# A change to a kernel

A Trainium2 kernel in Tile. Each change is traced through the code before it is run; then its result is given, and at the end why.

## The inputs

From the reference program:

~~~python
D_MODEL = 1024
BATCH = 1
SEQ = 256
DEPTH = 2
GRID_W = 64
CTX_LEN = 256
EPS = 1e-6
N_MOD = 6
SSD_HEADS = 16
SSD_HEAD_DIM = 64
SSD_INNER = SSD_HEADS * SSD_HEAD_DIM
SSD_GROUPS = 4
SSD_STATE = 128
SSD_CONV = 5
SSD_CHUNK = 128
SSD_BC = SSD_GROUPS * SSD_STATE
SSD_CONV_DIM = SSD_INNER + 2 * SSD_BC
SSD_STATE_COLS = SSD_CONV_DIM + 2 * SSD_HEADS
CF_CH = 1024
CF_KERNEL = 31
AB_IN = SSD_INNER + SSD_STATE_COLS + 2 * CF_CH
AB_OUT = SSD_INNER + CF_CH
HG_HEADS = 8
HG_DK = 128
HG_DV = D_MODEL // HG_HEADS
HG_KEY = HG_HEADS * HG_DK
HG_VAL = HG_HEADS * HG_DV
HG_CHUNK = 64
HG_IN = HG_KEY + 2 * HG_VAL + 2 * HG_KEY
N_EXPERTS = 16
N_EXPERT_GROUPS = 4
EXPERTS_PER_GROUP = N_EXPERTS // N_EXPERT_GROUPS
TOP_K = 2
D_EXPERT = 512
N_EVEN = (DEPTH + 1) // 2
N_ODD = DEPTH // 2
kernel_name = "hybrid_ssd_conformer_hgrn2_moe_dit"
~~~

The reference program's inputs, by name, type and shape:

~~~text
x: float32 [1, 256, 1024]
c: float32 [1, 1024]
ctx: float32 [1, 256, 1024]
c_ctx: float32 [1024]
mod_w: float32 [2, 1024, 6144]
mod_b: float32 [2, 6144]
norm_mix_g: float32 [2, 1024]
norm_ffn_g: float32 [2, 1024]
router_w: float32 [1024, 16]
router_b: float32 [16]
moe_w_gate: float32 [2, 16, 1024, 512]
moe_w_up: float32 [2, 16, 1024, 512]
moe_w_down: float32 [2, 16, 512, 1024]
ab_w_in: float32 [1, 1024, 5152]
ssd_conv_w: float32 [1, 5, 2048]
ssd_conv_b: float32 [1, 2048]
ssd_dt_bias: float32 [1, 2, 16]
ssd_a_log: float32 [1, 2, 16]
ssd_d: float32 [1, 16]
ssd_norm_g: float32 [1, 1024]
cf_dw_w: float32 [1, 31, 1024]
cf_dw_b: float32 [1, 1024]
cf_ln_g: float32 [1, 1024]
cf_ln_b: float32 [1, 1024]
ab_w_out: float32 [1, 2048, 1024]
hg_w_in: float32 [1, 1024, 5120]
hg_lb: float32 [2, 1024]
hg_norm_g: float32 [1, 128]
hg_w_out: float32 [1, 1024, 1024]
final_norm_g: float32 [1024]
~~~

## The kernel

This version passes the check below. Parts that the changes do not touch are left out, as marked.

~~~python
from contextlib import ExitStack
import concourse.bass as bass
import concourse.tile as tile
from concourse import mybir
F32 = mybir.dt.float32
BF16 = mybir.dt.bfloat16
F32R = mybir.dt.float32r
I32 = mybir.dt.int32
AF = mybir.ActivationFunctionType
ALU = mybir.AluOpType
AX = mybir.AxisListType
PSUM = bass.MemoryType.PSUM
DRAM = bass.MemoryType.DRAM
D = 1024
EPS = 1e-6
NH = 16
HP = 64
NEXP = 16
def bc(ap, shape):
    return ap.to_broadcast(shape)
# ... lines 21 to 25 left out
        self.tiles = {}
        self.loaded = 0
        self.rings = []
        self.held = False
# ... lines 30 to 34 left out
    def ring(self, tiles, last=None):
        self.rings.append((list(tiles), len(self.plan) if last is None else self.index[last] + 1))
        self.fill()
    def hold(self, held, fence=None):
        self.held, self.fence = held, fence
        self.fill()
    def until(self, key=None, fence=None):
        self.limit = 1 << 30 if key is None else self.index[key] + 1
        self.fence = fence
        self.fill()
# ... lines 45 to 62 left out
    def get(self, key):
        return self.tiles[key][0]
    def done(self, key):
        _, r, t = self.tiles.pop(key)
        r.append(t)
        self.fill()
def build(tc, I, out, dbg=None, stop=None, marks=None):
    nc = tc.nc
    ctx = ExitStack()
    def mark(label):
        if marks is not None:
            marks.append((label, int(nc.get_next_instruction_name()[2:])))
    PE, DV, SC, GP, SY = nc.tensor, nc.vector, nc.scalar, nc.gpsimd, nc.sync
# ... lines 76 to 79 left out
    def mm(o, l, r, start=True, stop=True):
        PE.matmul(o, l, r, start=start, stop=stop, skip_group_check=True)
    const = ctx.enter_context(tc.tile_pool(name="const", bufs=1))
    ringp = ctx.enter_context(tc.tile_pool(name="ringp", bufs=1))
    wp = ctx.enter_context(tc.tile_pool(name="wp", bufs=2))
    dram = ctx.enter_context(tc.tile_pool(name="dram", bufs=1, space=DRAM))
# ... lines 86 to 88 left out
    def ps_accn(i):
        return ps.tile([128, 512], F32, name=f"acc{i}", tag=f"acc{i}", bufs=1)
    def ps_acc():
        nacc[0] += 1
        return ps_accn(nacc[0] % 4)
    def ps_tr():
        return ps.tile([128, 512], F32, name="tr", tag="tr", bufs=2)
    def ps_y(shape=(128, 512)):
        return ps.tile(list(shape), F32, name="y", tag="y", bufs=2)
    live, pend = [], []
# ... lines 99 to 123 left out
        def done(self):
            self.free = True
# ... lines 126 to 159 left out
    TMP = Slots((lambda: wp.tile([128, 512], F32, name="tmp", tag="tmp", bufs=2), 2))
    S = Stream(nc)
# ... lines 162 to 168 left out
        for kh in range(2):
# ... lines 170 to 206 left out
        for hf in range(2):
# ... lines 208 to 212 left out
    moe_last = [("d", l, NEXP - 1, 1) for l in range(2)]
    def plan_hb(b):
        for kh in range(2):
            S.add(("hb", b, kh), rows(hw_in, 512 * kh, 4, 512 * b, 512))
    for hb in range(2):
# ... lines 218 to 225 left out
    for kh in range(2):
        plan_mod(1, 10 + kh)
        for hf in range(2):
            S.add(("ho", hf, kh), rows(hw_out, 512 * kh, 4, 512 * hf, 512))
    plan_moe(1)
    wbase = ctx.enter_context(tc.tile_pool(name="wbase", bufs=1))
    stack_m = ExitStack()
    mid = stack_m.enter_context(tc.tile_pool(name="mid", bufs=1))
# ... lines 234 to 242 left out
    S.ring([ringp.tile([128, 2048], F32, name=f"wring{i}") for i in range(3)])
# ... lines 244 to 251 left out
    def load_rows(name, ap, eng):
        n = ap.shape[0]
        where[name] = pos[0]
        o = 0
        while o < n:
            g, r = divmod(pos[0], 128)
            m = min(n - o, 128 - r)
            eng.dma_start(prow[r:r + m, g, :], ap[o:o + m])
            o += m
            pos[0] += m
    def chunks(ap):
        if len(ap.shape) == 1:
            return ap.rearrange("(k p) -> k p", p=128)
        return ap.rearrange("l (k p) -> (l k) p", p=128)
    jp = tmpc.tile([128, 128], I32, name="jp")
    GP.iota(jp, pattern=[[1, 128]], base=0, channel_multiplier=-1)
# ... lines 268 to 270 left out
    load_rows("cf_w", chunks(I["cf_dw_w"][0]), GP)
    load_rows("cf_b", chunks(I["cf_dw_b"][0]), GP)
    load_rows("cf_lng", chunks(I["cf_ln_g"][0]), GP)
    load_rows("cf_lnb", chunks(I["cf_ln_b"][0]), GP)
    load_rows("sc_w", chunks(I["ssd_conv_w"][0]), GP)
# ... lines 276 to 281 stand in the diff
    dtb = const.tile([32, 1], F32, name="dtb")
    GP.dma_start(dtb, I["ssd_dt_bias"][0].rearrange("d (h o) -> (d h) o", o=1))
    def bcast_load(name, ap, n, eng=GP):
        t = const.tile([128, n], F32, name=name)
        eng.dma_start(t, bass.AP(tensor=ap.tensor, offset=ap.offset, ap=[[0, 128], [1, n]]))
# ... lines 287 to 295 left out
        DV.tensor_scalar(t, jp, 0.0, None, op0=op)
        return t
    ident = mask("ident", ALU.is_equal)
# ... lines 299 to 319 left out
    def par(name, i=0, n=1):
        o = where[name] + i
        return pcolf[:, o:o + n]
    modc = [const.tile([128, 48, 2], F32, name=f"modc{l}") for l in range(2)]
# ... lines 324 to 336 left out
        acc = ps_acc()
        for kh in range(2):
# ... lines 339 to 348 left out
    def mod_gain(dst, l, v, gname, k0=0, n=8):
# ... lines 350 to 352 left out
        for _ in row_bcast_steps(dst, col):
            pass
    def row_bcast_steps(dst, col):
        for hf in range(2):
# ... lines 357 to 367 left out
    class Pieces:
        def __init__(self):
            self.lst, self.ready, self.n, self.pos, self.held, self.bufs = [], {}, 0, 0, [], []
        def buffers(self, units, end=None):
            self.bufs.append(([(u[:, 0:1024], u[:, 1024:2048]) for u in units], end))
        def ahead(self):
            while self.n < len(self.lst):
                f = self.lst[self.n]
                r = next((r for r, end in self.bufs if r and (end is None or self.n < end)), None)
                key = getattr(f, "key", None)
# ... lines 378 to 386 left out
        def next(self, keep=False):
            if not keep:
                self.release()
            self.ahead()
            v, r, b = self.ready.pop(self.pos)
            self.pos += 1
            self.held.append((r, b))
# ... lines 394 to 400 stand in the diff
            if w.shape[1] == 8:
                v = w[:, :, 128 * i:128 * i + 128]
# ... lines 403 to 408 left out
        f.key = key
        return f
    mark("norm")
    def unit(pool, name, dt=F32):
        return pool.tile([128, 2048], dt, name=name, tag=name, bufs=1)
    def quarter(u, i):
        return u[i // 4][:, 512 * (i % 4):512 * (i % 4) + 512]
    um = [unit(mid, f"um{i}") for i in range(7)]
# ... lines 417 to 422 left out
    for t in range(4):
        ss = const.tile([128, 1], F32, name="ss", tag="ss", bufs=4)
        SC.activation(wp.tile([128, D], BF16, name="sqd", tag="tmp", bufs=2), xld[t], AF.Square, accum_out=ss)
        r = rstd_of(ss, D, "rst")
        DV.tensor_scalar(xld[t], xld[t], r, None, op0=ALU.mult)
# ... lines 428 to 431 left out
    def to_channels(p, k, gain, shift, hi, lo):
        tmp = wp.tile([128, 512], F32, name="tmp", tag="tmp", bufs=2)
# ... lines 434 to 439 left out
    for hf in range(2):
# ... lines 441 to 462 left out
    def cm_gemm(acc, w, hh, hl, n=512, c0=0, step=lambda us: None):
# ... lines 464 to 476 left out
        return bass.AP(tensor=a.tensor, offset=a.offset, ap=[list(a.ap[0]), [79, 4], [1, 64]])
    US = Slots((lambda: eap.tile([128, UL], F32, name="u", tag="u", bufs=NU), NU))
    CA = Slots((lambda: eap.tile([128, 572], F32, name="ca", tag="ca", bufs=2), 2))
    SGS = Slots((lambda: eap.tile([128, 512], F32, name="sg", tag="sg", bufs=2), 2))
# ... lines 481 to 489 left out
        sg = sgs.ap
# ... lines 491 to 525 left out
        acc = ACC.main()
        cm_gemm(acc.ap, next_piece(), hh, hl, step=bg)
        pend.append(lambda: sink(acc))
    mods_done = set()
    def mod_task(l, b, slots=ACC):
        acc = slots.main()
        for kh in range(2):
# ... lines 533 to 571 left out
        for _ in range(3):
# ... lines 573 to 612 left out
        for hf in range(2):
            for kh in range(2):
                lst += [piece(("o", part, hf, kh), i, i == 1) for i in range(2)]
    def moe_pieces(l):
        def down(e):
            return [("d", l, e, hf) for hf in range(2)]
        n0 = len(lst)
        keys = []
        for e in range(NEXP):
            keys += [(n, l, e, kh) for n in "gu" for kh in range(2)] + (down(e - 1) if e else [])
        for key in keys + down(NEXP - 1):
# ... lines 624 to 630 stand in the diff
        lst += blk(4 + hb, (GP if hb else DV, GP)) + blk(6 + hb)
        lst += [piece(("hq", j), i, i == 1) for j in (2 * hb, 2 * hb + 1) for i in range(2)]
# ... lines 633 to 639 stand in the diff
    lbc = const.tile([128, 5, 8], F32, name="lbc")
    def lower_bounds():
        h0, h1 = par("hg_lb", 0, 8), par("hg_lb", 8, 8)
        DV.tensor_tensor(lbc[:, 0], h0, h1, op=ALU.max)
        DV.tensor_tensor(lbc[:, 1], h0, lbc[:, 0], op=ALU.subtract)
# ... lines 645 to 671 left out
        SC.activation(e, e, AF.Exp, scale=-1.0)
        yield
        DV.tensor_scalar(mx, xdt, 0.0, None, op0=ALU.max)
        DV.tensor_scalar(zz, e, 2.0, None, op0=ALU.add)
        DV.reciprocal(zz, zz)
        DV.tensor_tensor(zz, zz, e, op=ALU.mult)
        DV.tensor_tensor(z2, zz, zz, op=ALU.mult)
# ... lines 679 to 682 left out
        DV.scalar_tensor_tensor(rr, rr, 1.0, zz, op0=ALU.add, op1=ALU.mult)
# ... lines 684 to 709 left out
    def stile(name, shape, bufs=1, dt=F32):
        return sp.tile(list(shape), dt, name=name, tag=name, bufs=bufs)
    def heads(x):
        return x.rearrange("p c (b q) -> p (c b) q", q=64)
    def hb(x, d, t, h0=0, n=16):
# ... lines 715 to 717 left out
    XD, SEG, SCS = slots("xd", [128, 4, 64], 8), slots("seg", [128, 4, 128], 2), slots("sc", [128, 4, 128], 4)
# ... lines 719 to 728 left out
        for name, d, t, src in (("b1", 1, 1, None), ("f0", 0, 0, None), ("f1", 0, 1, "f0"), ("b0", 1, 0, "b1"),
                                ("b3", 1, 3, "b0"), ("f2", 0, 2, "f1")):
# ... lines 731 to 795 left out
        sg = yield from SEG.take()
        SC.activation(sg.ap.rearrange("p h l -> p (h l)"), p.ap, AF.Exp)
        p.done()
        while t not in CB:
# ... lines 800 to 887 left out
    og = sto_.enter_context(tc.tile_pool(name="og", bufs=1))
    uo = [unit(og, f"uo{i}", F32R if i < 4 else F32) for i in range(5)]
    oh, ol = ([quarter(uo, 8 * j + c) for c in range(8)] for j in range(2))
# ... lines 891 to 905 left out
        SC.activation(oh[i], sz, AF.Copy, scale=par("ssd_g", i))
# ... lines 907 to 926 left out
        cm_task(lambda acc, i=i: begin(z_gate(i, acc)))
# ... lines 928 to 933 left out
    xp = ctx.enter_context(tc.tile_pool(name="xp", bufs=1, side="right"))
    X = xp.tile([128, 4, D], F32, name="X")
# ... lines 936 to 938 left out
    DV.tensor_reduce(esel, ident.rearrange("p (j i) -> p i j", i=32)[:, 0:16, :], axis=AX.X, op=ALU.add)
    rb2 = xp.tile([128, 2, 16], F32, name="rb2")
    ssq = xp.tile([128, 4, 2], F32, name="ssq")
    rs = xp.tile([128, 4], F32, name="rs")
    epsc = xp.tile([128, 2], F32, name="epsc")
# ... lines 944 to 949 stand in the diff
    LT = Slots()
    LT.kinds = SZ.kinds + YQ.kinds
# ... lines 952 to 958 stand in the diff
        GP.memset(wrg, 0.0)
        for i in sorted(set(streams)):
            DV.tensor_tensor(wrg[:, :, i, 0:16], wr, bc(A4[l][:, :, i:i + 1], [128, 8, 16]), op=ALU.mult)
# ... lines 962 to 970 left out
    def router_pair(X, streams, xg, pr, hf):
        ts, i = (2 * pr, 2 * pr + 1), streams[2 * pr]
        sl, last = slice(512 * hf, 512 * hf + 512), 2 * pr + 2 == len(streams)
# ... lines 974 to 1013 left out
        if hf:
# ... lines 1015 to 1020 left out
            for j, t in enumerate(ts):
                mm(RT["l"].ap[:, 16 * t:16 * t + 16], x.ap[:, 128 * j:128 * j + 128], esel)
            x.done()
            if not last:
# ... lines 1025 to 1031 stand in the diff
        if c < D:
            SC.activation(v[:, c:], v[:, c:], AF.Copy, scale=rs[:, t:t + 1])
# ... lines 1034 to 1040 stand in the diff
    DV.memset(lsel, 0.0)
    for j in range(4):
        DV.memset(lsel[32 * j:32 * j + 1, :], 1.0)
# ... lines 1044 to 1055 left out
        while None in co:
# ... lines 1057 to 1064 left out
        SC.activation(mus.ap, pb.ap, AF.Copy, scale=1.0 / D)
# ... lines 1066 to 1110 left out
    def until(f):
        n = 0
        while not f():
            step()
            n += 1
            assert n < 500
    def tm_block(lhs, nt, sink, parts=1):
        accs, pieces = {}, []
        for s in range(parts):
            ts = range(nt // parts * s, nt // parts * (s + 1))
            accs.update((t, ACC.main()) for t in ts)
            for j in range(4):
# ... lines 1123 to 1135 left out
                if s:
                    P.release(1)
                    P.ahead()
    begin(rows_m2())
    begin(layer_norm())
    for part in (0, 1):
# ... lines 1142 to 1148 stand in the diff
                m = m2r[1 if t < 2 else 0]
                x = OT.now()
                if part:
                    DV.tensor_tensor(x.ap, acc.ap, m[:, sl], op=ALU.mult)
# ... lines 1153 to 1181 left out
    BIG = 1024.0
# ... lines 1183 to 1185 left out
    iot = const.tile([128, 96], F32, name="iot")
    GP.iota(iot, pattern=[[1, 96]], base=1, channel_multiplier=0, allow_small_or_imprecise_dtypes=True)
    tokf = const.tile([128, 2, 4], F32, name="tokf")
    for i in range(2):
        GP.iota(tokf[:, i], pattern=[[256 >> i, 4]], base=-int(BIG), channel_multiplier=2 >> i,
                allow_small_or_imprecise_dtypes=True)
    def beats(dst, v):
        def upper(d):
            DV.tensor_tensor(dst[:, :, d:d + 5 * (3 - d) + 1:5], v[:, :, 0:4 - d], v[:, :, d:4], op=ALU.is_ge)
        def lower(d):
            DV.tensor_tensor(dst[:, :, 4 * d:4 * d + 5 * (3 - d) + 1:5], v[:, :, d:4], v[:, :, 0:4 - d], op=ALU.is_gt)
        for d in (1, 2, 3):
            upper(d)
        for d in (1, 2, 3):
# ... lines 1200 to 1234 stand in the diff
        RT["l"].done()
        for i in sorted(set(streams)):
            t0, n = streams.index(i), streams.count(i)
            DV.tensor_tensor(sco[:, t0:t0 + n], sco[:, t0:t0 + n], bc(rb2[:, i:i + 1], [128, n, 16]), op=ALU.add)
# ... lines 1239 to 1246 left out
        wn, o2, q = (mt(n, [128, nt, 16]) for n in ("wn", "o2", "q"))
        oo = mt("oo", [128, nt, 16], dt=BF16)
        DV.tensor_reduce(gs.rearrange("p t g -> p (t g)"), pr, axis=AX.X, op=ALU.max)
        beats(bt, sel4)
        beats(vb, gs)
        wins_of(wn.rearrange("p t e -> p (t e)"), bt.bitcast(F32))
        wins_of(gw.rearrange("p t g -> p (t g)"), vb)
        DV.tensor_scalar(gw, gw, 3.0, None, op0=ALU.is_equal)
# ... lines 1255 to 1279 stand in the diff
            oh = mt("oneh", [128, nt, CAP], dt=F32R)
            DV.tensor_tensor(oh, bc(iot[:, None, 0:CAP], [128, nt, CAP]), bc(rank, [128, nt, CAP]), op=ALU.is_equal)
            yield
            yield
            p = ps_tr()
            for t in range(nt):
                mm(p[0:CAP, 0:4], oh[:, t], col[:, t], t == 0, t == nt - 1)
# ... lines 1287 to 1295 stand in the diff
                                  in_offset=bass.IndirectOffsetOnAxis(ap=ig[:, :1], axis=0),
                                  bounds_check=T - 1, oob_is_err=False)
        def scatter(y, ir):
            n = GP.indirect_dma_start(out=yD[:, :], out_offset=bass.IndirectOffsetOnAxis(ap=ir[:, :1], axis=0),
                                      in_=y, in_offset=None, bounds_check=2 * T - 1, oob_is_err=False)
# ... lines 1301 to 1303 left out
        IR = {}
        live = []
# ... lines 1306 to 1312 left out
        def stage_a(e):
            for r in slots(rv[:, :, 0:1, e].bitcast(F32), rv[:, :, 1:5, e]):
                if r is None:
                    yield
            ir, ig, ws = r
            IR[e] = (ir, ws)
            yield
            gather(xg[e % 2], ig)
            yield
# ... lines 1322 to 1326 left out
        def stage_b(e):
            hi, lo = (x.rearrange("p (k l) -> p k l", k=8) for x in xh[2 * (e % 2):2 * (e % 2) + 2])
            XT[e] = (hi, lo)
            pp = []
            for hf in range(2):
                p = ps_tr()
                for c in range(4):
                    k = 4 * hf + c
                    PE.transpose(p[:, CAP * c:CAP * c + CAP], xg[e % 2][:, 128 * k:128 * k + 128], ident[0:CAP, 0:CAP])
                yield
                split(p, hi, lo, slice(4 * hf, 4 * hf + 4))
            yield
        def gemm3(acc, lhs, k0, nk, last):
            for j in range(nk // 2):
                wh, wl = next_piece()
                for q in range(2):
                    k = k0 + 2 * j + q
                    a, b = lhs(k)
                    mm(acc[0:CAP], a, wh[:, q], k == 0, False)
                    mm(acc[0:CAP], a, wl[:, q], False, False)
                    mm(acc[0:CAP], b, wh[:, q], False, k == last)
# ... lines 1348 to 1356 stand in the diff
            SC.activation(s, ag[0:CAP], AF.Silu)
            DV.tensor_tensor(s, s, au[0:CAP], op=ALU.mult)
            for _ in range(5 if e < NEXP - 1 else 1):
                yield
            p = ps_tr()
            for c in range(4):
                PE.transpose(p[:, CAP * c:CAP * c + CAP], s[:, 128 * c:128 * c + 128], ident[0:CAP, 0:CAP])
            yield
            hi, lo = (x.rearrange("p (k l) -> p k l", k=4) for x in ah[2 * (e % 2):2 * (e % 2) + 2])
            split(p, hi, lo, slice(0, 4))
            HT[e] = (hi, lo)
            yield
# ... lines 1369 to 1378 left out
        def down(e):
            hi, lo = HT.pop(e)
            o = mt("yo", [CAP, D], 2)
            ir, ws = IR.pop(e)
# ... lines 1383 to 1389 left out
        def rows_m5():
            for i in sorted(set(streams)):
                for hf in range(2):
                    p = ps_tr()
                    for c in range(4):
                        k = 40 + 4 * hf + c
                        PE.transpose(p[:, 128 * c:128 * c + 128], bc(modc[l][:, k, i:i + 1], [128, 128]), ident)
# ... lines 1397 to 1411 stand in the diff
        run_all()
        begin(stage_a(1))
# ... lines 1414 to 1420 stand in the diff
            hi, lo = XT.pop(e)
            ag, au = ps_acc(), ps_acc()
            lhs = lambda k: (hi[:, k], lo[:, k])
            for _ in gemm3(ag, lhs, 0, 8, 7):
                pass
# ... lines 1426 to 1430 left out
            begin(stage_d(e, ag, au))
            if e:
                for _ in down(e - 1):
                    pass
        run_all()
# ... lines 1436 to 1443 stand in the diff
        nw = [0]
        most = nc.values_load(cnti[0:1, 0:1], min_val=0, max_val=T)
        with tc.If(most > CAP):
            rvD = dram.tile([128, nt * 5, 16], F32, name=f"rvD{l}")
            SY.dma_start(rvD[:, :, :], rv.bitcast(F32).rearrange("p t i e -> p (t i) e"))
            with tc.For_i(0, NEXP, 1) as e:
                col, colr = mt("col", [128, nt, 5]), mt("colr", [128, nt, 4], dt=F32R)
                SY.dma_start(col.rearrange("p t (i o) -> p (t i) o", o=1), rvD[:, :, bass.ds(e, 1)])
                DV.tensor_copy(colr, col[:, :, 1:5])
                def weights(w, r0, n, c0, wd):
                    nw[0] += 1
                    t = ow[nw[0] % 2]
                    src = I[w][l][bass.ds(e, 1), r0:r0 + 128 * n, c0:c0 + wd]
                    SY.dma_start(t, src.rearrange("o (k p) c -> p (o k) c", p=128))
                    return t
                for b in range(1, NB):
# ... lines 1460 to 1469 left out
                    gu = []
# ... lines 1471 to 1495 left out
    def combine(units, yD, X, streams):
        yt = []
        for t in range(len(streams)):
            y = units[t].rearrange("p (k d) -> p k d", k=2)
            SY.dma_start(y, yD[256 * t:256 * t + 256, :].rearrange("(p k) d -> p k d", k=2))
            yt.append(y)
        S.until()
        for t, y in enumerate(yt):
            a, b = slice(0, 640), slice(640, D)
            GP.tensor_tensor(y[:, 0, b], y[:, 0, b], y[:, 1, b], op=ALU.add)
            DV.tensor_tensor(y[:, 0, a], y[:, 0, a], y[:, 1, a], op=ALU.add)
            DV.tensor_tensor(y[:, 0, a], y[:, 0, a], RT["g", streams[t]][:, a], op=ALU.mult)
            DV.tensor_tensor(y[:, 0, b], y[:, 0, b], RT["g", streams[t]][:, b], op=ALU.mult)
            yield
            DV.tensor_tensor(X[:, t], X[:, t], y[:, 0], op=ALU.add)
            yield y[:, 0]
    def root(x):
        ss, r = (const.tile([128, 1], F32, name=n, tag=n, bufs=4) for n in ("ss", "rt"))
        SC.activation(wp.tile([128, D], BF16, name="sqd", tag="tmp", bufs=2), x, AF.Square, accum_out=ss)
        SC.activation(r, ss, AF.Sqrt, scale=1.0 / D, bias=epsc[:, 0:1])
        return r
    stg = ExitStack()
    hp = stg.enter_context(tc.tile_pool(name="hp", bufs=1, side="right"))
    masks = hp.tile([128, 904], F32, name="masks", tag="masks", bufs=1)
# ... lines 1520 to 1543 left out
    def mods_beside():
        for b in range(8, 9):
            mod_task(1, b)
        for _ in range(4):
# ... lines 1548 to 1554 stand in the diff
    stack_m.close()
    mark("norm1")
    hw = stg.enter_context(tc.tile_pool(name="hw", bufs=1))
    def hwt(name, shape, bufs=1, dt=F32):
        return hw.tile(list(shape), dt, name=name, tag=name, bufs=bufs)
    def fl(x):
        return x.rearrange("p h d -> p (h d)")
    hu = [unit(hw, f"hu{i}") for i in range(8)]
# ... lines 1563 to 1567 left out
    hc = stg.enter_context(tc.tile_pool(name="hc", bufs=1, side="right"))
# ... lines 1569 to 1573 left out
    def half_in(s):
        gain, shift = A1[1], modc[1][:, 0:8, :]
        i = 1 - s
        for kk in range(4):
# ... lines 1578 to 1583 left out
            tmp = wp.tile([128, 512], F32, name="tmp", tag="tmp", bufs=2)
# ... lines 1585 to 1642 left out
        pc = []
# ... lines 1644 to 1748 left out
        c0, c1 = (0, 1) if d == 0 else (1, 0)
# ... lines 1750 to 1762 left out
        pk = yield from k_transposed(a)
# ... lines 1764 to 1782 left out
        pk = yield from k_transposed(b)
# ... lines 1784 to 1810 left out
    def readout(hb):
        while (hb, 1, 0) not in odone or (hb, 1, 1) not in odone:
            yield
        ss = hwt("ss8", [128, 2, 4], 2)
# ... lines 1815 to 1836 left out
        for _ in range(3):
            yield
        pp = []
        for i in range(3):
# ... lines 1841 to 1846 left out
            if i:
                for j in range(2):
# ... lines 1849 to 1851 left out
                    lv = tail["otl"][:, k].rearrange("p (r c) -> p c r", r=4)
                    SC.activation(hv, pv, AF.Copy)
                    DV.tensor_tensor(lv, pv, hv.bitcast(F32), op=ALU.subtract)
# ... lines 1855 to 1861 stand in the diff
    for t in range(4):
        next(cb)
# ... lines 1864 to 1879 left out
    for hb in range(2):
# ... lines 1881 to 1933 left out
    S.ring([hc.tile([128, 2048], F32, name=f"hr{i}", tag=f"hc{i}", bufs=1) for i in "hl"], last=moe_last[1])
    mod_task(1, 9)
    for hf in range(2):
        g = [FS.main() for _ in range(2)]
        def raw(a, acc, g=g, hf=hf):
# ... lines 1939 to 1953 left out
    tw = stw.enter_context(tc.tile_pool(name="tw", bufs=1, side="right"))
    hwt2 = lambda name, shape, bufs=1, dt=F32: tw.tile(list(shape), dt, name=name, tag=name, bufs=bufs)
    mark("out1")
    xg_hu = [hu[3][:, D * t:D * t + D] for t in range(2)]
# ... lines 1958 to 1964 left out
    def out_add(hf, a):
        sl = slice(512 * hf, 512 * hf + 512)
        tmp = quarter(hu, 9 + a)
# ... lines 1968 to 1977 left out
    for kh in range(2):
        mod_task(1, 10 + kh, PS)
        P.ahead()
# ... lines 1981 to 1987 stand in the diff
                for a in range(2):
                    for q in range(2):
                        k = 4 * kh + 2 * i + q
# ... lines 1991 to 1994 left out
                    if kh and i:
                        pend.append(lambda hf=hf, a=a: out_add(hf, a))
# ... lines 1997 to 2003 stand in the diff
    if stop == "mix1":
# ... lines 2005 to 2029 stand in the diff
        "moe_w_gate", "moe_w_up", "moe_w_down", "ab_w_in", "ssd_conv_w", "ssd_conv_b", "ssd_dt_bias",
        "ssd_a_log", "ssd_d", "ssd_norm_g", "cf_dw_w", "cf_dw_b", "cf_ln_g", "cf_ln_b", "ab_w_out",
        "hg_w_in", "hg_lb", "hg_norm_g", "hg_w_out", "final_norm_g"]
_OUTS = [((1, 256, 1024), "float32")]
def kernel(**inputs):
# ... lines 2035 to 2045 left out
    shape, dtype = _OUTS[0]
# ... lines 2047 to 2051 left out
~~~

## The check

Each version is built for the chip and then run in the instruction-level simulator with its race detector on. The run must end, and the outputs must be finite and agree with the reference within bounds. A version can fail by a data race, a semaphore race, a deadlock, NaN or inf, wrong values, a read of memory that it has not written, or a refusal by the build. The simulator fills memory that was never written with NaN and refuses most reads of bytes that still belong to an earlier tile. Tile gives a tile its slot at its first write; tiles of one tag take their slots in the order in which the code first writes them, while other ready work may be reordered; a deadlock over slots is found when the kernel is built.

## Change 1, to the kernel above

~~~diff
--- before.py
+++ after.py
@@ -276,6 +276,7 @@
     load_rows("sc_b", chunks(I["ssd_conv_b"][0]), GP)
     load_rows("ssd_g", chunks(I["ssd_norm_g"][0]), GP)
     load_rows("hg_lb", chunks(I["hg_lb"]), GP)
+    load_rows("fin_g", chunks(I["final_norm_g"]), GP)
     npar = pos[0]
     wdt = const.tile([128, 8, 32], F32, name="wdt")
     GP.dma_start(wdt, rows(w_in, 0, 8, DT0, 32))
@@ -394,7 +395,7 @@
             return v
     P = Pieces()
     next_piece = P.next
-    P.buffers([wbase.tile([128, 2048], F32R, name=f"wb{i}") for i in range(2)])
+    P.buffers([wbase.tile([128, 2048], F32R, name=f"wb{i}", tag=f"wb{i}", bufs=1) for i in range(2)])
     def piece(key, i, last, **kw):
         def f(buf):
             w = S.get(key)
@@ -624,7 +625,7 @@
             for i in range(2):
                 lst.append(piece(key, i, i == 1, eng=GP if (len(lst) - n0) % 4 == 3 else DV))
         return len(lst)
-    moe_end = [moe_pieces(0)]
+    moe_end = moe_pieces(0)
     def blk(b, engs=(GP, GP)):
         return [piece(("hb", b, kh), i, i == 1, eng=engs[i]) for kh in range(2) for i in range(2)]
     for hb in range(2):
@@ -633,7 +634,6 @@
         lst += blk(8 + hb)
     lst += blk(2) + blk(3)
     lst += [piece(("ho", hf, kh), i, i == 1, eng=(GP, DV)[i]) for kh in range(2) for hf in range(2) for i in range(2)]
-    moe_end.append(moe_pieces(1))
     dtT = e1.tile([32, 512], F32, name="dtT")
     sm5 = mid.tile([128, 5, 2, 4, 16], F32, name="sm5", tag="sm5", bufs=1)
     dt, la, eac, dte_, dec = (sm5[:, i] for i in range(5))
@@ -944,6 +944,7 @@
     DV.memset(epsc, EPS)
     rrp = ctx.enter_context(tc.tile_pool(name="rr", bufs=1, side="right"))
     rows_g, rows_s = (rrp.tile([128, 2 * D], F32, name=f"rows_{n}") for n in "gs")
+    hD = dram.tile([512, D], F32, name="hD")
     RT = {(n, i): x[:, D * i:D * i + D] for n, x in (("g", rows_g), ("s", rows_s)) for i in range(2)}
     xg_um = [um[6 - 3 * (t // 2)][:, D * (t % 2):D * (t % 2) + D] for t in range(4)]
     uc = [unit(mid, f"um{i}", F32R) for i in (0, 1, 2, 5)]
@@ -952,7 +953,6 @@
     ANY = Slots()
     ANY.kinds = ACC.kinds + TRS.kinds
     def router_pre(l, streams, pool):
-        RT["hD"] = dram.tile([512 >> l, D], F32, name=f"hD{l}")
         RT.pop("rows", None)
         wrg = RT["w"] = pool.tile([128, 8, 2, 32], F32, name="wrg")
         RT["sqd"] = pool.tile([128, 512], BF16, name="sqd")
@@ -1025,7 +1025,7 @@
                 while "rows" not in RT:
                     yield
                 for j, t in enumerate(ts):
-                    moe_row(xg, t, i, D - D * j)
+                    moe_row_out(xg, t, i, D - D * j)
                 S.ring([um[6]], last=moe_last[0])
     def moe_row(xg, t, i, c):
         v, s_ = xg[t], RT["s", i]
@@ -1034,7 +1034,9 @@
             GP.tensor_tensor(v[:, c:], v[:, c:], s_[:, c:], op=ALU.add)
         if c:
             DV.scalar_tensor_tensor(v[:, 0:c], v[:, 0:c], rs[:, t:t + 1], s_[:, 0:c], op0=ALU.mult, op1=ALU.add)
-        SY.dma_start(RT["hD"][128 * t:128 * t + 128, :], v)
+    def moe_row_out(xg, t, i, c):
+        moe_row(xg, t, i, c)
+        SY.dma_start(hD[128 * t:128 * t + 128, :], xg[t])
     stack_o = ExitStack()
     op_ = stack_o.enter_context(tc.tile_pool(name="op", bufs=1, side="right"))
     lsel = const.tile([128, 128], F32, name="lsel")
@@ -1142,7 +1144,7 @@
         o_h, o_l = ((oh, ol), (fh, fl_))[part]
         if part:
             until(lambda: len(fl_) == 8)
-            P.buffers([unit(og, "uo4", F32R), unit(mid, "um4", F32R)], end=moe_end[0])
+            P.buffers([unit(og, "uo4", F32R), unit(mid, "um4", F32R)], end=moe_end)
         for hf in range(2):
             sl = slice(512 * hf, 512 * hf + 512)
             def add(t, acc, part=part, hf=hf, sl=sl):
@@ -1200,35 +1202,9 @@
             lower(d)
     def wins_of(dst, b):
         DV.tensor_reduce(dst, b.rearrange("p n (j i) -> p (n j) i", i=4), axis=AX.X, op=ALU.add)
-    def moe(l, X, streams, mem, beside=None, then=None):
+    def route(streams, mt, bt, rv, vb, rows, ps_small):
         nt = len(streams)
-        T = 128 * nt
-        CAP = 96 if nt == 4 else 64
-        NB = -(-T // CAP)
-        mark(f"rout{l}")
-        hD = RT["hD"]
-        yD = dram.tile([2 * T, D], F32, name=f"yD{l}")
-        st = ExitStack()
-        mp = st.enter_context(tc.tile_pool(name=f"mp{l}", bufs=1, side="right"))
-        def mt(name, shape, bufs=1, dt=F32):
-            return mp.tile(list(shape), dt, name=name, tag=name, bufs=bufs)
-        bt, rv = mem.get("small") or (mt("bt", [128, 64 * nt], dt=F32R), mt("rv", [128, 80 * nt], dt=F32R))
         bt = bt.rearrange("p (a b) -> p a b", b=16)
-        rv = rv.rearrange("p (t i e) -> p t i e", t=nt, i=5)
-        vb = mt("vb", [128, nt, 16])
-        GP.memset(vb, 0.0)
-        GP.tensor_copy(bt.rearrange("p (q n) b -> p q n b", q=4), bc(vb[:, None], [128, 4, nt, 16]))
-        for t in range(nt):
-            GP.tensor_copy(rv[:, t, 2, :], bc(tokf[:, 1, t:t + 1], [128, 16]))
-        xg = [mem["xg"][0:CAP, D * i:D * i + D] for i in range(2)]
-        hs = mem["rows"]
-        moe_row(hs, nt - 2, streams[-1], D)
-        moe_row(hs, nt - 1, streams[-1], 512 if nt == 2 else 0)
-        if nt > 2:
-            S.hold(False)
-            S.ring([rows_s], last=("hb", 4, 1))
-            S.hold(True)
-            S.until(moe_last[l])
         e16 = lambda x: x.rearrange("p (t e) -> p t e", e=16)
         sco, sel = mt("sco", [128, nt, 16]), mt("sel", [128, nt, 16])
         DV.tensor_tensor(sco, e16(RT["l"].ap[:, 0:16 * nt]), bc(rs[:, 0:nt, None], [128, nt, 16]), op=ALU.mult)
@@ -1255,25 +1231,63 @@
         og = bc(gw.rearrange("p t g -> p (t g)")[:, :, None], [128, 4 * nt, 4])
         f4 = lambda x: x.rearrange("p t (g j) -> p (t g) j", j=4)
         DV.scalar_tensor_tensor(f4(oo), f4(wn), 2.0, og, op0=ALU.is_ge, op1=ALU.mult)
-        pk = ps_acc()
+        pk = ps_small()
         fl = lambda x: x.rearrange("p t e -> p (t e)")
         mm(pk[:, 0:16 * nt], mSUb, fl(oo), True, False)
         for t in range(nt - 1):
             n = nt - 1 - t
             mm(pk[:, 16 * (t + 1):16 * nt], onesb, fl(oo)[:, 0:16 * n], False, t == nt - 2)
-        pc = ps_acc()
+        pc = ps_small()
         for t in range(nt):
             mm(pc[:, 0:16], onesb, oo[:, t], t == 0, t == nt - 1)
         DV.tensor_tensor(q, sco, oo, op=ALU.mult)
         wt = mt("wt", [128, nt])
         DV.tensor_reduce(wt, q, axis=AX.X, op=ALU.add)
-        DV.scalar_tensor_tensor(f4(o2), f4(wn), 2.0, og, op0=ALU.is_equal, op1=ALU.mult)
+        if rows:
+            DV.scalar_tensor_tensor(f4(o2), f4(wn), 2.0, og, op0=ALU.is_equal, op1=ALU.mult)
         DV.reciprocal(wt, wt)
-        DV.tensor_tensor(rv[:, :, 1, :], o2, bc(tokf[:, 0, 0:nt, None], [128, nt, 16]), op=ALU.add)
+        if rows:
+            DV.tensor_tensor(rv[:, :, 4, :], o2, bc(tokf[:, 0, 0:nt, None], [128, nt, 16]), op=ALU.add)
         DV.tensor_tensor(q, q, bc(wt[:, :, None], [128, nt, 16]), op=ALU.mult)
-        DV.tensor_copy(rv[:, :, 3, :], q)
-        DV.tensor_tensor(rv[:, :, 4, :], q, rv[:, :, 3, :].bitcast(F32), op=ALU.subtract)
+        DV.tensor_copy(rv[:, :, 2, :], q)
+        DV.tensor_tensor(rv[:, :, 3, :], q, rv[:, :, 2, :].bitcast(F32), op=ALU.subtract)
         DV.scalar_tensor_tensor(rv[:, :, 0, :], e16(pk[:, 0:16 * nt]), 1.0, oo, op0=ALU.add, op1=ALU.mult)
+        return pc
+    def routing_tiles(nt, mt, bt, rv):
+        vb = mt("vb", [128, nt, 16])
+        GP.memset(vb, 0.0)
+        GP.tensor_copy(bt.rearrange("p (q n b) -> p q n b", q=4, b=16), bc(vb[:, None], [128, 4, nt, 16]))
+        for t in range(nt):
+            GP.tensor_copy(rv[:, t, 1, :], bc(tokf[:, 1, t:t + 1], [128, 16]))
+        return vb
+    def largest(mt, pc):
+        cnt, cnti = mt("cnt", [128, 1]), mt("cnti", [128, 1], dt=I32)
+        DV.tensor_reduce(cnt, pc[:, 0:16], axis=AX.X, op=ALU.max)
+        DV.tensor_copy(cnti, cnt)
+        return cnti
+    def moe(l, X, streams, mem, beside, then):
+        nt = len(streams)
+        T = 128 * nt
+        CAP = 96
+        NB = -(-T // CAP)
+        mark(f"rout{l}")
+        yD = dram.tile([2 * T, D], F32, name=f"yD{l}")
+        st = ExitStack()
+        mp = st.enter_context(tc.tile_pool(name=f"mp{l}", bufs=1, side="right"))
+        def mt(name, shape, bufs=1, dt=F32):
+            return mp.tile(list(shape), dt, name=name, tag=name, bufs=bufs)
+        bt, rv = mem["small"]
+        rv = rv.rearrange("p (t i e) -> p t i e", t=nt, i=5)
+        vb = routing_tiles(nt, mt, bt, rv)
+        xg = [mem["xg"][0:CAP, D * i:D * i + D] for i in range(2)]
+        hs = mem["rows"]
+        moe_row_out(hs, nt - 2, streams[-1], D)
+        moe_row_out(hs, nt - 1, streams[-1], 0)
+        S.hold(False)
+        S.ring([rows_s], last=("hb", 4, 1))
+        S.hold(True)
+        S.until(moe_last[l])
+        pc = route(streams, mt, bt, rv, vb, True, ps_acc)
         mark(f"exp{l}")
         scat = []
         def slots(rank, col):
@@ -1287,9 +1301,9 @@
             yield
             ir, ig = mt("ir", [CAP, 1], 6, I32), mt("ig", [CAP, 1], 4, I32)
             ws = mt("ws", [CAP, 1], 6)
-            DV.tensor_scalar(ig, p[0:CAP, 1:2], BIG, None, op0=ALU.add)
-            DV.tensor_scalar(ir, p[0:CAP, 0:1], BIG, None, op0=ALU.add)
-            DV.tensor_reduce(ws, p[0:CAP, 2:4], axis=AX.X, op=ALU.add)
+            DV.tensor_scalar(ig, p[0:CAP, 0:1], BIG, None, op0=ALU.add)
+            DV.tensor_scalar(ir, p[0:CAP, 3:4], BIG, None, op0=ALU.add)
+            DV.tensor_reduce(ws, p[0:CAP, 1:3], axis=AX.X, op=ALU.add)
             yield ir, ig, ws
         def gather(x, ig):
             GP.indirect_dma_start(out=x, out_offset=None, in_=hD[:, :],
@@ -1348,9 +1362,9 @@
                 step()
                 yield
         HT = {}
-        ah = list(mem["ah"]) + [mt(f"ah{i}", [128, 4 * CAP], dt=F32R) for i in range(4 - len(mem["ah"]))]
+        ah = list(mem["ah"]) + [mt(f"ah{i}", [128, 4 * CAP], dt=F32R) for i in range(2)]
         def sgt():
-            return mem["sg"][0:CAP] if "sg" in mem else mt("sg", [CAP, 512])
+            return mt("sg", [CAP, 512])
         def stage_d(e, ag, au):
             yield
             s = sgt()
@@ -1397,15 +1411,11 @@
                     SC.activation(RT["g", i][:, 512 * hf:512 * hf + 512], p, AF.Copy)
                     yield
                     yield
-        cnt = mt("cnt", [128, 1])
-        cnti = mt("cnti", [128, 1], dt=I32)
         begin(stage_a(0))
         run_all()
         S.hold(False, lambda t: GP.memset(t[:, 0:1], 0.0))
         S.ring(mem["ring"](), last=moe_last[l])
-        DV.tensor_reduce(cnt, pc[:, 0:16], axis=AX.X, op=ALU.max)
-        DV.tensor_copy(cnti, cnt)
-        P.buffers(mem["mw"], end=moe_end[l])
+        cnti = largest(mt, pc)
         P.ahead()
         xh = mem["xh"]()
         begin(stage_b(0))
@@ -1414,7 +1424,7 @@
         run_all()
         begin(stage_a(2))
         for e in range(NEXP):
-            if beside and e == NEXP - 5:
+            if e == NEXP - 5:
                 begin(beside())
             if e == NEXP - 3:
                 begin(rows_m5())
@@ -1436,8 +1446,7 @@
         for _ in down(NEXP - 1):
             pass
         run_all()
-        if then:
-            then()
+        then()
         P.release()
         mark(f"comb{l}")
         ow = [u.rearrange("p (k c) -> p k c", k=4) for u in mem["ow"][0:2]]
@@ -1548,7 +1557,7 @@
             step()
     S.ring([rows_g], last=("u", 0, NEXP - 5, 1))
     sm = mid.tile([128, 640], F32R, name="sm", tag="sm5", bufs=1)
-    yD = moe(0, X, [1, 1, 0, 0], {"until": {13: ("mod", 1, 8, 1)}, "mw": [], "xg": um[3], "rows": xg_um, "ow": uo[0:4], "ring": lambda: [unit(mid, f"um{i}") for i in range(2)],
+    yD = moe(0, X, [1, 1, 0, 0], {"until": {13: ("mod", 1, 8, 1)}, "xg": um[3], "rows": xg_um, "ow": uo[0:4], "ring": lambda: [unit(mid, f"um{i}") for i in range(2)],
                                   "small": (sm[:, 0:256], sm[:, 256:576]), "ah": [u[:, 1536:1920] for u in uc[2:4]],
                                   "xh": lambda: [u[:, 768 * i:768 * i + 768] for u in uc[2:4] for i in range(2)]}, hg_consts, mods_beside)
     sto_.close()
@@ -1855,7 +1864,7 @@
                 pp[i - 1].done()
             yield
         tail["t", hb] = True
-    P.buffers([unit(hw, f"hu{i}", F32R) for i in (8, 9)], end=moe_end[0] + 4)
+    P.buffers([unit(hw, f"hu{i}", F32R) for i in (8, 9)], end=moe_end + 4)
     SC.activation(epsc[:, 1:2], epsc[:, 0:1], AF.Sqrt)
     cb = combine(hu[0:4], yD, X, [1, 1, 0, 0])
     r = []
@@ -1981,7 +1990,7 @@
         until(lambda: ("t", kh) in tail)
         if kh:
             rest_hu()
-            S.ring(hu[9:], last=moe_last[1])
+            S.ring([unit(hw, f"hu{i}") for i in range(2)] + hu[9:], last=moe_last[1])
         for hf in range(2):
             for i in range(2):
                 wh, wl = next_piece()
@@ -1997,7 +2006,6 @@
                 step()
                 rest_hu()
     drain()
-    S.hold(True)
     P.release()
     stw.close()
     dump("Xmix1", X[:, 2:4])
@@ -2005,25 +2013,229 @@
         stg.close()
         ctx.close()
         return
-    S.ring([rows_g], last=("u", 1, NEXP - 5, 1))
-    yD = moe(1, X[:, 2:4], [0, 0], {"until": {}, "mw": [unit(hw, f"hu{i}", F32R) for i in range(2)], "sg": hp.tile([128, 904], F32, name="sg1", tag="masks", bufs=1)[:, 0:512], "ring": lambda: [rows_s], "xg": hu[3], "rows": xg_hu,
-                                    "ow": hu[4:8], "ah": [],
-                                    "xh": lambda: (lambda u: [quarter(u, i) for i in range(4)])([unit(hw, "hu2", F32R)])})
-    fg = RT["g", 1]
-    GP.dma_start(fg, bass.AP(tensor=I["final_norm_g"].tensor, offset=I["final_norm_g"].offset, ap=[[0, 128], [1, D]]))
+    T, CAP = 256, 64
+    mark("rout1")
+    st = ExitStack()
+    mp = st.enter_context(tc.tile_pool(name="mp1", bufs=1, side="right"))
+    def mt(name, shape, bufs=1, dt=F32):
+        return mp.tile(list(shape), dt, name=name, tag=name, bufs=bufs)
+    XL = X[:, 2:4]
+    bt, rv = mt("bt", [128, 128], dt=F32R), mt("rv", [128, 2, 4, 16], dt=F32R)
+    vb = routing_tiles(2, mt, bt, rv)
+    S.ring([rows_g], last=moe_last[1])
+    for t in range(2):
+        moe_row(xg_hu, t, 0, D if t else 512)
+    S.ring([rows_s] + [unit(wbase, f"wb{i}") for i in range(2)], last=moe_last[1])
+    res = [[ps_accn(2 * t + hf) for hf in range(2)] for t in range(2)]
+    pc = route([0, 0], mt, bt, rv, vb, False, ps_tr)
+    for t in range(2):
+        for hf in range(2):
+            mm(res[t][hf], ident, XL[:, t, 512 * hf:512 * hf + 512], True, False)
+    mark("exp1")
+    h = [xg_hu[t].rearrange("p (k c) -> p k c", k=8) for t in range(2)]
+    mk = hp.tile([128, 904], F32, name="mk", tag="masks", bufs=1)
+    gh, itok = mk[:, 0:512], mk[:, 512:512 + T]
+    GP.iota(itok, pattern=[[1, T]], base=0, channel_multiplier=0, allow_small_or_imprecise_dtypes=True)
+    fg = [wp.tile([128, 512], F32, name="fg", tag="tmp", bufs=2) for _ in range(2)]
+    xy = unit(hw, "hu2")
+    n_xy = [0, 0]
+    cnti = largest(mt, pc)
+    live1 = []
+    def begin1(g):
+        live1.append(g)
+        next(g, None)
+    def step1():
+        for g in list(live1):
+            if next(g, live1) is live1:
+                live1.remove(g)
+    def run1():
+        while live1:
+            step1()
+    def slots1(rank, col):
+        oh = mt("oneh", [128, 2, 2, CAP], 3, F32R)
+        DV.tensor_tensor(oh, bc(iot[:, None, None, 0:CAP], [128, 2, 2, CAP]), bc(rank[:, :, :, None], [128, 2, 2, CAP]),
+                         op=ALU.is_equal)
+        yield
+        p = ps_tr()
+        for t in range(2):
+            mm(p[:, 0:4], oh[:, t].rearrange("p c l -> p (c l)"), col[:, t], t == 0, t == 1)
+        yield
+        tw = mt("tw", [128, 2], 3)
+        DV.tensor_scalar(tw[:, 0:1], p[:, 1:2], BIG, None, op0=ALU.add)
+        DV.tensor_reduce(tw[:, 1:2], p[:, 2:4], axis=AX.X, op=ALU.add)
+        back = mt("back", [128, T], 3)
+        DV.tensor_scalar(back, itok, tw[:, 0:1], tw[:, 1:2], op0=ALU.is_equal, op1=ALU.mult)
+        yield oh, back
+    def gather1(oh):
+        n_xy[0] += 1
+        x = quarter([xy], n_xy[0] % 2).rearrange("p (k l) -> p k l", k=8)
+        p = ps_tr()
+        for k in range(8):
+            for t in range(2):
+                mm(p[:, CAP * k:CAP * k + CAP], h[t][:, k], oh[:, t, 0].bitcast(F32), k == 0 and t == 0, t == 1)
+            if k == 3:
+                yield
+        yield
+        SC.activation(x.rearrange("p k l -> p (k l)"), p, AF.Copy)
+        yield x
+    def hidden_half(acc, x, w, kh, o):
+        for k in range(4):
+            for c in range(2):
+                mm(acc[CAP * c:CAP * c + CAP, o:o + 256], x[:, 4 * kh + k], w[:, k, 256 * c:256 * c + 256],
+                   kh == 0 and k == 0, kh == 1 and k == 3)
+            if k % 2:
+                yield
+    def hidden(acc):
+        s_ = mt("sg", [128, 256], 2)
+        SC.activation(s_, acc[:, 0:256], AF.Silu)
+        DV.tensor_tensor(s_, s_, acc[:, 256:512], op=ALU.mult)
+        yield
+        yield
+        p = ps_tr()
+        for j in range(2):
+            PE.transpose(p[:, 128 * j:128 * j + 128], s_[:, 128 * j:128 * j + 128], ident)
+        yield
+        a = mt("hT", [128, 2, 2, CAP], 2)
+        SC.activation(a.rearrange("p j c l -> p (j c l)"), p[:, 0:256], AF.Copy)
+        yield a
+    def down1(a, w):
+        y = ps_tr()
+        for k in range(4):
+            for hf in range(2):
+                mm(y[CAP * hf:CAP * hf + CAP], a[:, k % 2, k // 2], w[hf][:, k], k == 0, k == 3)
+            if k % 2:
+                yield
+        yield
+        n_xy[1] += 1
+        o = quarter([xy], 2 + n_xy[1] % 2)
+        DV.tensor_tensor(o, y, gh, op=ALU.mult)
+        yield o
+    def add1(o, back, last):
+        for t in range(2):
+            for hf in range(2):
+                sl = slice(CAP * hf, CAP * hf + CAP)
+                mm(res[t][hf], back[sl, 128 * t:128 * t + 128], o[sl], False, last)
+    OH, BACK, XT1, HT1 = {}, {}, {}, {}
+    def value(g, put):
+        for v in g:
+            if v is None:
+                yield
+            else:
+                put(v)
+    def stage_a(e):
+        yield from value(slots1(rv[:, :, 0:1, e].bitcast(F32), rv[:, :, :, e]), lambda v: OH.update({e: v[0]}) or BACK.update({e: v[1]}))
+    def stage_b(e):
+        yield from value(gather1(OH.pop(e)), lambda v: XT1.update({e: v}))
+    def stage_d(e, acc):
+        yield
+        yield from value(hidden(acc), lambda v: HT1.update({e: v}))
+    def stage_e(e, a):
+        keys = [("d", 1, e, hf) for hf in range(2)]
+        g = down1(a, [S.get(k) for k in keys])
+        n = 0
+        for v in g:
+            n += 1
+            if n == 3:
+                for k in keys:
+                    S.done(k)
+            if v is None:
+                yield
+        for _ in range(2 if e < NEXP - 1 else 0):
+            yield
+        add1(v, BACK.pop(e), e == NEXP - 1)
+    def rows_on(dst, col):
+        for hf in range(2):
+            p = ps_tr()
+            for c in range(4):
+                PE.transpose(p[:, 128 * c:128 * c + 128], bc(col(4 * hf + c), [128, 128]), ident)
+            yield
+            dst(hf, p)
+            yield
+    begin1(stage_a(0))
+    run1()
+    begin1(stage_b(0))
+    begin1(stage_a(1))
+    run1()
+    begin1(rows_on(lambda hf, p: SC.activation(gh[CAP * hf:CAP * hf + CAP], p[CAP * hf:CAP * hf + CAP], AF.Copy),
+                   lambda c: modc[1][:, 40 + c, 0:1]))
+    begin1(stage_a(2))
+    for e in range(NEXP):
+        if e == 8:
+            begin1(rows_on(lambda hf, p: SC.activation(fg[hf], p, AF.Copy),
+                           lambda c: par("fin_g", c)))
+        while e not in XT1:
+            step1()
+        x, acc = XT1.pop(e), ps_y()
+        for i, n in enumerate("gu"):
+            for kh in range(2):
+                key = (n, 1, e, kh)
+                for _ in hidden_half(acc, x, S.get(key), kh, 256 * i):
+                    step1()
+                S.done(key)
+                if i and not kh and e + 1 < NEXP:
+                    begin1(stage_b(e + 1))
+                if i and kh and e + 3 < NEXP:
+                    begin1(stage_a(e + 3))
+        begin1(stage_d(e, acc))
+        if e:
+            while e - 1 not in HT1:
+                step1()
+            begin1(stage_e(e - 1, HT1.pop(e - 1)))
+            for _ in range(3):
+                step1()
+    while NEXP - 1 not in HT1:
+        step1()
+    SC.activation(epsc[:, 1:2], epsc[:, 0:1], AF.Sqrt)
+    begin1(stage_e(NEXP - 1, HT1.pop(NEXP - 1)))
+    run1()
     mark("comb1")
-    cb = combine(hu[4:6], yD, X[:, 2:4], [0, 0])
-    r, o = [], []
-    for t in range(3):
-        if t < 2:
-            next(cb)
-        if t:
-            DV.reciprocal(r[t - 1], r[t - 1])
-            DV.scalar_tensor_tensor(o[t - 1], X[:, 1 + t], r[t - 1], fg, op0=ALU.mult, op1=ALU.mult)
-            SY.dma_start(out[0, 128 * t - 128:128 * t, :], o[t - 1])
-        if t < 2:
-            o.append(next(cb))
-            r.append(root(X[:, 2 + t]))
+    ow = [hu[4 + i].rearrange("p (k c) -> p k c", k=4) for i in range(2)]
+    nw = [0]
+    most = nc.values_load(cnti[0:1, 0:1], min_val=0, max_val=T)
+    with tc.If(most > CAP):
+        rvD = dram.tile([128, 8, 16], F32, name="rvD1")
+        SY.dma_start(rvD[:, :, :], rv.bitcast(F32).rearrange("p t i e -> p (t i) e"))
+        with tc.For_i(0, NEXP, 1) as e:
+            col, colr = mt("col", [128, 2, 4]), mt("colr", [128, 2, 4], dt=F32R)
+            SY.dma_start(col.rearrange("p t (i o) -> p (t i) o", o=1), rvD[:, :, bass.ds(e, 1)])
+            DV.tensor_copy(colr, col)
+            def weights(w, r0, c0):
+                nw[0] += 1
+                t = ow[nw[0] % 2]
+                src = I[w][1][bass.ds(e, 1), r0:r0 + 512, c0:c0 + 512]
+                SY.dma_start(t, src.rearrange("o (k p) c -> p (o k) c", p=128))
+                return t
+            for b in range(1, T // CAP):
+                DV.tensor_scalar(col[:, :, 0], col[:, :, 0], -float(CAP), None, op0=ALU.add)
+                *_, (oh, back) = slots1(col[:, :, 0:1], colr)
+                *_, x = gather1(oh)
+                acc = ps_y()
+                for i, w in enumerate(("moe_w_gate", "moe_w_up")):
+                    for kh in range(2):
+                        for _ in hidden_half(acc, x, weights(w, 512 * kh, 0), kh, 256 * i):
+                            pass
+                *_, a = hidden(acc)
+                *_, o = down1(a, [weights("moe_w_down", 0, 512 * hf) for hf in range(2)])
+                add1(o, back, True)
+    ss, r = mt("fss", [128, 2, 2]), mt("fr", [128, 2])
+    junk = mt("junk", [128, 512], dt=BF16)
+    for t in range(2):
+        for hf in range(2):
+            SC.activation(junk, res[t][hf], AF.Square, accum_out=ss[:, t, hf:hf + 1])
+    for t in range(2):
+        DV.tensor_scalar(r[:, t:t + 1], ss[:, t, 0:1], 1.0 / D, EPS, op0=ALU.mult, op1=ALU.add)
+        SC.activation(r[:, t:t + 1], ss[:, t, 1:2], AF.Sqrt, scale=1.0 / D, bias=r[:, t:t + 1])
+        DV.reciprocal(r[:, t:t + 1], r[:, t:t + 1])
+        for hf in range(2):
+            sl = slice(512 * hf, 512 * hf + 512)
+            o = XL[:, t, sl]
+            if hf:
+                SC.activation(o, res[t][hf], AF.Copy, scale=r[:, t:t + 1])
+                GP.tensor_tensor(o, o, fg[hf], op=ALU.mult)
+            else:
+                DV.scalar_tensor_tensor(o, res[t][hf], r[:, t:t + 1], fg[hf], op0=ALU.mult, op1=ALU.mult)
+            (SC if hf else SY).dma_start(out[0, 128 * t:128 * t + 128, sl], o)
+    st.close()
     stg.close()
     ctx.close()
 _INS = ["x", "c", "ctx", "c_ctx", "mod_w", "mod_b", "norm_mix_g", "norm_ffn_g", "router_w", "router_b",
~~~

### Trace

1. Hunks in order.
   - `load_rows("fin_g", …)` adds 8 rows to `prow`.
   - `wb0`/`wb1` get explicit tags.
   - `moe_end` becomes an int, and layer 1 leaves `lst`.
   - `hD` becomes one DRAM tile [512, D].
   - `moe_row` is split from its store.
   - The `rv` columns are reordered to rank, token, hi, lo, row.
   - `route`, `routing_tiles` and `largest` are factored out of `moe`.
   - `hu0`/`hu1` join the stream ring.
   - Layer 1 is rewritten. It gathers by one-hot matmul, adds into four `acc` banks, has new tags in `mp1`, new `mk`, `xy` and `fg`, a new overflow loop and a new final norm.

2. Column order in layer 0. `col = rv[:, :, 1:5, e]` is token, hi, lo, row. `ig` reads `p[0:CAP, 0:1]`, `ws` reads `1:3`, and `ir` reads `3:4`. The writers are `rv[:, t, 1, :]` for the token, `rv[:, :, 2, :]` and `3` for the weights, and `rv[:, :, 4, :]` for the row under `rows=True`. All five are written and they match. The overflow path copies `col[:, :, 1:5]` in the same order.

3. Layer 1 has `rv` [128, 2, 4, 16] and passes all four columns. The result is rank, token, hi, lo. `tw` takes `p[:, 1:2]` + 1024 and the sum of `2:4`. Could an empty slot hit a token? Its token is 0 + 1024, while `itok` spans 0..255, so `back` is 0 there. `o2` is never written with `rows=False`, and never read.

4. Slot shapes. `oh` is [128, 2, 2, 64]; flattening (c l) gives 128 columns, so partitions 64c+l carry slot l twice. Both operands of that matmul are F32R. In `gather1`, `h[t][:, k]` and `oh.bitcast(F32)` are both F32. `x[:, k]` holds channel 128k+q for 64 slots, 8·64 = 512 columns, one bank.

5. Do the start flags destroy partial sums? In `gather1` only k=0, t=0 starts, so every later 64-column group finds clear bits, overwrites at t=0 and adds at t=1. In `hidden_half`, gate finishes (kh=1, k=3) before up starts at columns 256. The Trainium skill's PSUM page says a start clears bits and not data over the bank × written quadrants. c=0 and c=1 lie in different quadrants. Gate data survives.

6. Hidden indices. `acc[64c+l, j']` is hidden channel 256c+j'. The transpose gives `a[q, j, c, l]` with channel 256c+128j+q. `down1` uses `a[:, k % 2, k // 2]`, so k=1 is j=1, c=0, channel 128+q, and k=2 is channel 256+q. These match weight row 128k+q. `y` starts once per half, in separate quadrants.

7. `add1`: half hf sits on partitions 64hf.., and goes with `back[sl]`. Each `res[t][hf]` bank gets expert writes from a single row tile (0 for hf=0, 64 for hf=1), after a full-array `ident` write that starts the group. So two partial row tiles never share a bank. The four groups occupy acc0..3, and no later code calls `ps_acc` or `ps_accn`. The total is 4 + 2 `tr` + 2 `y` = 8 banks.

8. `RT["l"]` may sit in an `acc` or `tr` bank. It is read into `sco` before `RT["l"].done()`, before `pk`, and before the `ident` matmuls. `pc` is a `tr` tile read by `largest` before further rotation matters. No cycle arises.

9. Startup and generator order.
   - `stage_a` needs two steps after `begin1`. `stage_b(1)` at e=0 finds OH[1] thanks to `run1()`.
   - At e=7, `stage_b(8)` uses OH[8], whose `stage_a` began at the end of e=5. At e=14, `stage_b(15)` uses `stage_a(15)` from e=12.
   - `oneh` has 3 buffers, and a(e+3) reuses slot e, whose gather is already traced.

10. `back` has bufs=3. At the end of e, `back(e+3)` is traced while `add1(e)` comes only in e+2. Is this a slot deadlock? The write of `back(e+3)` waits for `add1(e)`, which needs `hT(e)`, `y(e)` and `o(e)`. None of these reads `back(e+3)`. The `tr` tiles before them are released by `tw` writes; `tw(e+3)` needs `back(e)` written, which needs `add1(e-3)`, in e-1. `tw(e+4)` needs `add1(e-2)`. The chain always runs backwards, and other ready work may pass the blocked write. It stalls without closing a cycle.

11. `down1` keys: plan order is g0 g1 u0 u1, then the down halves of e-1, and use follows that. `S.done` comes at n=3, after both matmul groups are traced. The ring now holds at least wring×3, hc×2, hu0/1, rows_g, rows_s and wb×2, so six live keys fit.

12. Reused buffers. `rows_s` enters the ring after both `moe_row` calls read it. `wb` comes after `P.release()`. `mk` replaces `masks` in 904 columns (512+256 = 768 used). `gh` is written in four steps during e=0, which has eight, before `down1(0)`. `fg` takes both `tmp` slots, written from e=8, with no later `tmp` tile printed. `hu0`/`hu1` enter the ring at kh=1, after `rest_hu()`. The printed later use is `quarter(hu, 9 + a)`, which lies in hu2; the lines of `rest_hu` are left out.

13. `prow` capacity for 8 more rows is in lines left out. `chunks` accepts the 1-D `final_norm_g`, and `par("fin_g", c)` is a [128,1] column.

14. Operand rules. `y*gh` and `s_*acc` each have one PSUM input. In the final norm GpSimd touches only `o` and `fg`, both SBUF. `back` uses two F32 pointer scalars. K=64 operands start at 0 or 64 on both sides. Empty slots gather zeros and Silu(0)=0, so no NaN arises.

15. Final norm. `r = ss0/D + EPS`, then sqrt(ss1/D + r), then the reciprocal. The residual came in through `ident`. `X` is overwritten only after that, with the order tracked. The overflow branch keeps adding with start False onto banks whose bits are set; its two down weights alternate between hu4 and hu5.

16. Space in `mp1`: oneh 3 KiB, back 3 KiB, sg 2 KiB, hT 2 KiB, junk 1 KiB and small ones. The removed `yo` pair alone was 8 KiB. Growth is negative.

17. Weighing: no printed line yields a fault. The riskiest new access is the early refill of `hu0`/`hu1`, followed by the three-deep `back`. The latter is closed by `add1` depending on nothing blocked. The forecast is a pass, with some doubt for `hu0`/`hu1` and `prow`.

Verdict before the run: it passes the check (chance of passing: 75 in 100).

### Result

The version deadlocked.

~~~text
DeadlockException: Deadlock detected!
Tile back_9616 (needed by I-9617, InstTensorScalarPtr from kernel.py::2067) is waiting for a slot of tag 'back' (without tag= or offset=, a tile's tag is its name) of pool 'mp1' (bufs=3); all of that tag's slots are held by back_9489, back_9517, back_9547.
If the tiles on a line above must be live at the same time, raise bufs= for their tag or give some of them another tag.
  line 2260, in kernel: with _tile.TileContext(nc) as tc:
~~~

## Trying a fix

I-9617, the `DV.tensor_scalar` of `slots1`, needs a fourth `back` tile. The names fit expert 3, with experts 0 to 2 holding the three slots. At the end of pass `e`, `stage_a(e + 3)` begins, and two steps later it writes `back(e + 3)`. `add1(e - 1)` is traced only in the second step of pass `e + 1`, because `stage_e` yields twice after `o`. Hence experts e-1 to e+3 are open together: five. `add1(0)` also needs `o(0)`, a later Vector instruction than the blocked write, so that write likely holds back the work that would free its slot. Step 10 let later work pass it. The change's new `bufs=3` sets this off. Five slots match the pipeline and keep its order. `oneh` ends at the gather and `tw` at the `back` write, so their three suffice.

~~~diff
--- before.py
+++ after.py
@@ -2064,5 +2064,5 @@
         DV.tensor_scalar(tw[:, 0:1], p[:, 1:2], BIG, None, op0=ALU.add)
         DV.tensor_reduce(tw[:, 1:2], p[:, 2:4], axis=AX.X, op=ALU.add)
-        back = mt("back", [128, T], 3)
+        back = mt("back", [128, T], 5)
         DV.tensor_scalar(back, itok, tw[:, 0:1], tw[:, 1:2], op0=ALU.is_equal, op1=ALU.mult)
         yield oh, back
~~~

With five slots, `back(4)` takes the fifth while experts 0 to 3 are open, and `add1(0)` is traced before `back(5)`. Later passes repeat that count. The two extra tiles cost 2 KiB per partition in `mp1`, below the 8 KiB that the removed `yo` pair took. The `tr` tiles never exceed two open in the recounted steps. Doubt remains over a fault behind the deadlock, in the overflow loop or in left-out lines such as `rest_hu`. Chance of passing: 70 in 100.

The patched version passed the check.

The run confirms that five `back` slots let the build finish and the check pass; the patched version was not run on a chip. It does not show why the scheduler failed to pass the blocked write. The patch cures the fault, keeps every overlap of the pipeline, and gives up 2 KiB per partition in `mp1`.

## Why change 1 failed

A first write waits while all slots of its tag are held, as the printed message states. A tag therefore needs as many slots as it has tiles live in code order, unless later ready work can be relied on to overtake the blocked write. Before the change no `back` tile existed: layer 1 wrote each expert's rows out with `scatter` and added them in `combine`.

On a chip. The build stops while the instructions are being ordered, so no program exists and nothing reaches a chip.

The trace in hindsight. Step 10 went wrong. It found the right tag and asked "Is this a slot deadlock?", but closed with "It stalls without closing a cycle". It relied on "other ready work may pass the blocked write", which is scheduler behaviour and not a line that closes the suspicion.

Its own observation, that `back(e+3)` is traced while `add1(e)` comes only in e+2, already implied more than three live tiles. Counting them in code order against `bufs` would have pointed to the deadlock. The observation holds from e=1 on, where the three `step1()` calls at the end of the pass reach the write. At e=0 those calls are skipped, so the fourth tile is written in the second step of e=1, still ahead of the first `add1`.

`oneh`, also with three buffers, differs: `gather1` of the old expert is written before the new `oh`.

Step 17 repeated the closure as "closed by `add1` depending on nothing blocked", and so ranked the real fault second, behind the refill of `hu0`/`hu1`, which the passing run did not fault.

To carry over. When a software pipeline writes a tile several experts ahead of its last reader, count in code order the largest number of tiles live at once. If that exceeds `bufs` and the engines' order is fixed, treat it as a likely slot deadlock and do not rely on later work overtaking the blocked write.
